# A change to a kernel

A Trainium2 kernel in Tile for eight cores. Each change is traced through the code before it is run; then its result is given, and at the end why.

## The inputs

From the reference program:

~~~python
D_MODEL = 2048
BATCH = 1
SEQ = 256
DEPTH = 1
RWKV_HEAD_DIM = 64
RWKV_HEADS = (D_MODEL // 2) // RWKV_HEAD_DIM
RWKV_DIM = RWKV_HEADS * RWKV_HEAD_DIM
DECAY_LORA = 64
ICLR_LORA = 64
GATE_LORA = 160
ATTN_HEAD_DIM = 64
ATTN_Q_HEADS = (D_MODEL // 2) // ATTN_HEAD_DIM
ATTN_KV_HEADS = max(1, ATTN_Q_HEADS // 8)
ATTN_GROUP = ATTN_Q_HEADS // ATTN_KV_HEADS
WINDOW = 128
FFN_DIM = 4 * D_MODEL
NORM_EPS = 1e-6
RWKV_GN_EPS = 64e-5
N_BRANCHES = 2
RWKV_COLS = 3 * RWKV_DIM + DECAY_LORA + ICLR_LORA + GATE_LORA
ATTN_Q_COLS = ATTN_Q_HEADS * ATTN_HEAD_DIM
ATTN_KV_COLS = ATTN_KV_HEADS * ATTN_HEAD_DIM
ATTN_COLS = ATTN_Q_COLS + 2 * ATTN_KV_COLS
GATE_COLS = N_BRANCHES * D_MODEL
IN_COLS = RWKV_COLS + ATTN_COLS + GATE_COLS
kernel_name = "hybrid_rwkv7_swa_sink_alibi_block"
_first_inputs = setup_float32
~~~

The reference program's inputs, by name, type and shape, before any split over the cores:

~~~text
x: bfloat16 [1, 256, 2048]
c: bfloat16 [1, 2048]
w_ada: bfloat16 [1, 2048, 12288]
b_ada: bfloat16 [1, 12288]
norm1_gain: bfloat16 [1, 2048]
w_in: bfloat16 [1, 2048, 8736]
b_in: bfloat16 [1, 8736]
rwkv_mix: bfloat16 [1, 3360]
rwkv_w0: bfloat16 [1, 1024]
rwkv_w2: bfloat16 [1, 64, 1024]
rwkv_a0: bfloat16 [1, 1024]
rwkv_a2: bfloat16 [1, 64, 1024]
rwkv_g2: bfloat16 [1, 160, 1024]
rwkv_k_k: bfloat16 [1, 1024]
rwkv_k_a: bfloat16 [1, 1024]
rwkv_r_k: bfloat16 [1, 16, 64]
rwkv_ln_w: bfloat16 [1, 1024]
rwkv_ln_b: bfloat16 [1, 1024]
attn_sinks: bfloat16 [1, 16]
w_branch_rwkv: bfloat16 [1, 1024, 2048]
w_branch_attn: bfloat16 [1, 1024, 2048]
w_out: bfloat16 [1, 2048, 2048]
norm2_gain: bfloat16 [1, 2048]
w_up: bfloat16 [1, 2048, 8192]
w_down: bfloat16 [1, 8192, 2048]
final_gain: bfloat16 [2048]
~~~

## The kernel

This version passes the check below. Parts that the changes do not touch are left out, as marked.

~~~python
import numpy as np
import ml_dtypes
import concourse.bass as bass
from concourse import mybir
BF = mybir.dt.bfloat16
F32 = mybir.dt.float32
ALU = mybir.AluOpType
ACT = mybir.ActivationFunctionType
AX = mybir.AxisListType
GROUPS = [list(range(8))]
ALL = ("core_a", "core_b", "hbm")
KAPPA = float(np.exp(-0.5))
NEG = -1e30
def input_shard_spec():
    col3 = (None, None, ALL)
    return {
        "rwkv_w0": (None, ALL), "rwkv_a0": (None, ALL), "rwkv_k_k": (None, ALL), "rwkv_k_a": (None, ALL),
        "rwkv_ln_w": (None, ALL), "rwkv_ln_b": (None, ALL), "rwkv_r_k": (None, ALL, None),
        "rwkv_w2": col3, "rwkv_a2": col3, "rwkv_g2": col3,
        "attn_sinks": (None, ALL),
        "w_branch_rwkv": col3, "w_branch_attn": col3, "w_out": col3, "w_up": col3,
        "w_down": (None, ALL, None),
        "norm2_gain": (None, ALL), "final_gain": (ALL,),
    }
def _tables():
# ... lines 26 to 41 left out
    for c in range(8):
        for q in range(36):
# ... lines 44 to 46 left out
            elif j < 128:
                v = (0.0, 0.0, 0.0, 1.0)
            else:
                v = (0.5, 0.5, 0.5, 0.0)
            percore[c, q, :4] = v
# ... lines 52 to 54 left out
def kernel(tc, ins, outs):
    nc = tc.nc
    V, S, T, G, SY = nc.vector, nc.scalar, nc.tensor, nc.gpsimd, nc.sync
# ... lines 58 to 60 left out
    per_d = nc.inline_tensor(percore_np, name="tabp")
    pid = SY.partition_id()
    with tc.sbuf_pool(name="co", bufs=1) as co, tc.sbuf_pool(name="wt", bufs=8) as wt, \
            tc.sbuf_pool(name="tp", bufs=2) as tp, \
            tc.psum_pool(name="mm", bufs=2) as mm, tc.psum_pool(name="rw", bufs=3) as rw, \
            tc.psum_pool(name="xa", bufs=1) as xa, tc.psum_pool(name="tr", bufs=2) as tr:
        def big(n, shape=(128, 256), dt=F32, tag=None):
            return co.tile(list(shape), dt, name=n, tag=tag or n)
# ... lines 69 to 79 left out
        PIECES = (((0, 2), (2, 2)), ((0, 2), (2, 1), (3, 1)))
        fiG = [[big(f"fiG{h}{g}", (128, 8, 64 * n), BF) for g, n in PIECES[h]] for h in range(2)]
        sqT = [big(f"sqT{h}", (128, 8 * (h + 1) + 1)) for h in range(2)]
        sqG = [sqT[h][:, 0:8 * (h + 1)].rearrange("p (r f) -> p r f", r=8) for h in range(2)]
        snT = [big(f"snT{h}", (128, 9)) for h in range(2)]
        snG = [snT[h][:, 0:8].rearrange("p (r f) -> p r f", r=8) for h in range(2)]
        shared = [modG, loG, yaG] + yrG + meG + xG + fiG[0] + fiG[1] + sqG + snG
        paced = []
        SYNC = mybir.DependencyInfo(mybir.DependencyClass.Sync, mybir.DependencyReason.DATA)
        def load(dst, src, after=None, depth=0, eng=SY):
            i = eng.dma_start(out=dst, in_=src)
            i = getattr(i, "ins", i)
            if after is not None:
                tc.add_manual_dep(i, getattr(after, "ins", after).name, SYNC, reason="keep the DMA rings free for an exchange")
            if depth:
                if len(paced) >= depth:
                    tc.add_manual_dep(i, paced[-depth].name, SYNC, reason="bounded DMA queue")
                paced.append(i)
            return i
        def row(ap):
            return ap.rearrange("(o d) -> o d", o=1)
        def load_half(t, src, depth=3, after=None):
            for q in range(2):
                load(t[:, q * 8:(q + 1) * 8, :], src[:, q * 8:(q + 1) * 8, :], after if q == 0 else None, depth)
        def wtile(shape=(128, 16, 256)):
            return wt.tile(list(shape), BF, name="w")
        wadaT = ins["w_ada"][0].rearrange("(p k) (s d) -> p k s d", k=16, s=6)
        def load_ada(s, depth=3, after=None):
            t = wtile()
            load_half(t, wadaT[:, :, s, bass.ds(pid * 256, 256)], depth, after)
            return t
        with tc.manual_schedule():
# ... lines 112 to 122 left out
            LW = big("LW", (36, 10, 128), BF)
# ... lines 124 to 140 left out
            VQ = big("VQ", (6, 128), BF)
            VP = big("VP", (7, 128), BF)
            for i, n in enumerate(["rwkv_w0", "rwkv_a0", "rwkv_k_k", "rwkv_k_a", "rwkv_ln_w", "rwkv_ln_b"]):
                load(VP[i:i + 1, :], ins[n][:, :], eng=G)
            load(VP[6:7, :], ins["rwkv_r_k"].rearrange("o h d -> o (h d)"), eng=G)
# ... lines 146 to 155 left out
            VR = big("VR", (28, 128), BF)
# ... lines 157 to 166 left out
            VL = big("VL", (2, 36), BF)
# ... lines 168 to 175 left out
            with tc.collective(replica_groups=GROUPS, shared_outs=[t[:] for t in shared], sems=23) as cc:
                sems = list(cc.sems)
                def gather(dst, src):
                    s = sems.pop(0)
                    inc = cc.remote_dma_broadcast_einops(dst[:], src, remote_sem=s, repeat="R p f -> S p R f")
                    cc.wait_inc(s, inc, acquire=[dst[:]])
                    gate_of.append(G.memset(gate[:], 0.0))
                    return gate_of[-1]
# ... lines 184 to 188 left out
                ssq1 = [tp.tile([128, 1], F32, name="ssq") for _ in range(2)]
                def x_transpose(a, q, on_act):
                    pt = mm.tile([128, 8, 128], BF, name="mm")
                    for k in range(8):
                        T.transpose(pt[:, k, :], x_t[:, a, (q * 8 + k) * 128:(q * 8 + k + 1) * 128], ident)
                    dst = xT[:, a, q * 8:(q + 1) * 8, :]
                    if on_act is None:
                        return pt
                    if on_act:
                        S.copy(dst, pt[:])
                    else:
                        V.tensor_copy(dst, pt[:])
                def x_ssq(a):
                    S.activation(junk[:, a], x_t[:, a], ACT.Square, accum_out=ssq1[a][:])
                def x_pow(a):
                    V.tensor_scalar(ssq1[a][:], ssq1[a][:], 1.0 / 2048, 1e-6, ALU.mult, ALU.add)
                    G.tensor_tensor(ssq1[a][:], ssq1[a][:], mhalf[:, 0:1], ALU.pow)
                def x_rsb(a):
                    rb = tp.tile([128, 128], F32, name="rb", tag="gsq")
                    V.tensor_scalar(rb[:], identf[:], 0.0, ssq1[a][:], ALU.mult, ALU.add)
                    prb = tr.tile([128, 128], F32, name="tr")
                    T.matmul(prb[:], rb[:], identf[:], start=True, stop=True)
                    S.copy(rsb1[:, a * 128:(a + 1) * 128], prb[:])
                XX = xa.tile([128, 512], F32, name="X")
                X = XX[:, 0:384]
                def warm(n):
                    for _ in range(n):
                        T.matmul(X, zer[:, 0:128], zer[:, 0:384], start=True, stop=True, skip_group_check=True)
                def keep(n):
                    for _ in range(n):
                        T.matmul(XX[:, 384:512], zer[:, 0:128], zer[:, 0:128], start=True, stop=True, skip_group_check=True)
                warm(8)
                ct = big("ct", (128, 16))
                cact = big("cact", (128, 16, 2), BF)
                S.activation(ct[:], c_t[:], ACT.Tanh, scale=0.5)
                V.tensor_scalar(ct[:], ct[:], 0.5, 0.5, ALU.mult, ALU.add)
                V.tensor_tensor(ct[:], c_t[:], ct[:], ALU.mult)
# ... lines 226 to 233 left out
                VRT = big("VRT", (128, 28))
                def ada_cols(s, dst):
                    ps = tr.tile([128, 2, 2], F32, name="tr")
                    for m in range(2):
                        for k in range(16):
                            T.matmul(ps[:, m, :], ada[s][:, k, m * 128:(m + 1) * 128], cact[:, k, :], start=k == 0, stop=k == 15)
                    V.tensor_tensor(dst, ps[:, :, 0], VRT[:, 16 + s:28:6], ALU.add)
                    return V.tensor_tensor(dst, ps[:, :, 1], dst, ALU.add)
                ps1 = rw.tile([128, 2, 2], F32, name="rw")
# ... lines 243 to 245 left out
                pvr = tr.tile([128, 28], BF, name="tr")
# ... lines 247 to 250 left out
                ps0 = [rw.tile([128, 2], F32, name="rw") for _ in range(2)]
# ... lines 252 to 270 left out
                VB = big("VB", (8, 128), BF)
# ... lines 272 to 291 left out
                wlf = co.tile([128, 16, 36], F32, name="wlf", tag="x1")
# ... lines 293 to 297 left out
                for k0 in (0, 8):
                    ks = slice(k0, k0 + 8)
                    V.tensor_copy(wlh[:, ks, 0:36], wlf[:, ks])
                    V.tensor_tensor(wlh[:, ks, 64:100], wlf[:, ks], wlh[:, ks, 0:36], ALU.subtract)
# ... lines 302 to 308 left out
                def scale_x(lo, hi):
                    for k in range(lo, hi):
                        V.tensor_scalar(xs[:, k, 0:256].rearrange("p (a t) -> p a t", a=2), xT[:, :, k, :], sgn[:, k // 2, k % 2:k % 2 + 1], None, ALU.mult)
                def scale_act(*ks):
                    for k in ks:
                        S.activation(xs[:, k, 0:256].rearrange("p (a t) -> p a t", a=2), xT[:, :, k, :], ACT.Copy, scale=sgn[:, k // 2, k % 2:k % 2 + 1])
                warm(1)
                plc = tr.tile([36, 2], F32, name="tr")
                for k in range(16):
                    T.matmul(plc[:], w_lo[:, k, :], shh[:, k // 2, k % 2, :], start=k == 0, stop=k == 15)
                pvl = tr.tile([36, 2], BF, name="tr")
                T.transpose(pvl[:], VL[:], ident[0:2, 0:2])
                plo = rw.tile([100, 256], F32, name="rw")
                for a in range(2):
                    ko = list(range(16)) if a == 0 else list(range(8, 16)) + list(range(8))
                    for k in ko:
                        T.matmul(plo[:, a * 128:(a + 1) * 128], wlh[:, k, :], xT[:, a, k, :], start=k == ko[0], stop=k == ko[-1])
                for k in (13, 14, 15):
                    G.tensor_scalar(xs[:, k, 0:256].rearrange("p (a t) -> p a t", a=2), xT[:, :, k, :], sgn[:, k // 2, k % 2:k % 2 + 1], None, ALU.mult)
                prb = tr.tile([128, 128], F32, name="tr")
                rb = tp.tile([128, 128], F32, name="rb", tag="gsq")
# ... lines 330 to 337 left out
                pvq = tr.tile([128, 13], BF, name="tr")
# ... lines 339 to 342 left out
                lo_l = co.tile([36, 256], F32, name="lo_l", tag="th")
                S.copy(lo_l[:], plo[64:100, :])
                S.copy(rsb1[:, 128:256], prb[:])
                lo_s = co.tile([36, 256], F32, name="lo_s", tag="kkn")
# ... lines 347 to 349 left out
                def proj(w, order=range(16)):
                    ps = mm.tile([128, 257], F32, name="mm")
                    order = list(order)
                    for k in order:
                        T.matmul(ps[:], w[:, k, :], xs[:, k, 0:257], start=k == order[0], stop=k == order[-1])
                    return ps
                def proj_steps(w, box, lo=0, step=4, x=xs):
                    ps = mm.tile([128, 257], F32, name="mm")
                    for k in range(16):
                        T.matmul(ps[:], w[:, k, lo:lo + 128], x[:, k, 0:257], start=k == 0, stop=k == 15)
                        if k == 15:
                            box.append(ps)
                        if k % step == step - 1:
                            yield
                def normed(ps, bias):
                    c = tp.tile([128, 1], F32, name="pc", bufs=4)
                    V.tensor_tensor(c[:], ps[:, 256:257], bias, ALU.add)
                    t = tp.tile([128, 256], F32, name="shT", bufs=2)
                    V.tensor_tensor(t[:], ps[:, 0:256], rsb1[:], ALU.mult)
                    return t, c
                def shift_a(ps, n, c, om, dve=None):
                    P = tp.tile([n, 257], F32, name="shP", bufs=2)
                    V.tensor_tensor(P[:, 1:257], ps[:, 0:256], rsb1[0:n, :], ALU.mult)
                    V.tensor_scalar(P[:, 0:1], c, -1.0, None, ALU.mult)
                    t = tp.tile([n, 256], F32, name="shT", bufs=2)
                    if dve:
                        dve.tensor_scalar(t[:], P[:, 1:257], om, c, ALU.mult, ALU.add)
                    else:
                        S.activation(t[:], P[:, 1:257], ACT.Identity, scale=om, bias=c)
                    return P, t
                def shift_b(Pt, mixv, dst):
                    P, t = Pt
                    V.scalar_tensor_tensor(dst, P[:, 0:256], mixv, t[:], ALU.mult, ALU.add)
                lo_f = co.tile([36, 256], F32, name="lo_f", tag="sw")
                scale_act(9, 8, 7)
                Plo = tp.tile([36, 257], F32, name="shP", bufs=2)
                V.tensor_tensor(Plo[:, 1:257], lo_s[:], rsb1[0:36, :], ALU.mult)
                V.tensor_scalar(Plo[:, 0:1], clo[:], -1.0, None, ALU.mult)
                tlo = tp.tile([36, 256], F32, name="shT", bufs=2)
# ... lines 389 to 392 left out
                KK, RK, LNW, LNB = vq[:, 8:9], vq[:, 12:13], vq[:, 10:11], vq[:, 11:12]
# ... lines 394 to 396 left out
                lo_t = co.tile([36, 256], F32, name="lo_t", tag="th")
                S.activation(lo_t[:], lo_f[:], ACT.Tanh, scale=per[0:36, 0:1])
                lo_b = co.tile([36, 256], F32, name="lo_b", tag="kkn")
                V.tensor_scalar(lo_b[:], lo_f[:], per[0:36, 3:4], per[0:36, 2:3], ALU.mult, ALU.add)
# ... lines 401 to 431 left out
                def rkv_a(ps, j, dve=None):
                    c = tp.tile([128, 1], F32, name="pc", bufs=4)
                    V.tensor_tensor(c[:], ps[:, 256:257], vq[:, j:j + 1], ALU.add)
                    return shift_a(ps, 128, c[:], omm[:, j:j + 1], dve)
                def rkv_b(Pt, j):
                    t = big(f"rkv{j}", dt=BF)
                    shift_b(Pt, vq[:, 3 + j:4 + j], t[:])
                    return t
# ... lines 440 to 443 left out
                ksq = big("ksq", dt=BF)
                S.activation(ksq[:], kT[:], ACT.Square, scale=KK)
                pz = rw.tile([128, 256], F32, name="rw")
                for i, r in enumerate((0, 1)):
                    T.matmul(pz[:], LW[:, i, :], loG[:, r, :], start=i == 0, stop=i == 1)
                pa = rw.tile([128, 256], F32, name="rw")
                for i, r in enumerate((1, 2, 3)):
                    T.matmul(pa[:], LW[:, 2 + i, :], loG[:, r, :], start=i == 0, stop=i == 2)
                pss = rw.tile([128, 2, 2], F32, name="rw")
# ... lines 453 to 455 left out
                sw = big("sw")
                S.activation(sw[:], pz[:], ACT.Tanh, scale=0.5, bias=hv[:, 0:1])
                rn = big("rn", (128, 2, 2))
                V.tensor_scalar(rn[:], pss[:], 1e-24, None, ALU.max)
                G.tensor_tensor(rn[:].rearrange("p a h -> p (a h)"), rn[:].rearrange("p a h -> p (a h)"), mhalf[:], ALU.pow)
                vT = rkv_b(Ptv, 2)
                th = big("th")
                S.activation(th[:], pa[:], ACT.Tanh, scale=0.5, bias=hv[:, 1:2])
                pq_ = mm.tile([128, 257], F32, name="mm")
                def proj_q(ks):
                    for k in ks:
                        T.matmul(pq_[:], w_q[:, k, :], xs[:, k, 0:257], start=k == 0, stop=k == 15)
                proj_q(range(0, 4))
                pvt = mm.tile([128, 2, 128], F32, name="mm")
# ... lines 470 to 475 left out
                for h in range(2):
                    t = tp.tile([128, 384], F32, name="abias")
                    G.tensor_scalar(t[:], ndist, per[:, 4 + h:5 + h], None, ALU.mult)
                    abias.append(t)
                def attention():
# ... lines 481 to 486 left out
                    pkd = tr.tile([128, 256], F32, name="tr")
# ... lines 488 to 490 left out
                    pva = tr.tile([128, 2, 128], BF, name="tr")
# ... lines 492 to 502 left out
                    def scores(h):
                        p0 = 64 * h
                        ps = tr.tile([128, 384], F32, name="tr")
                        T.matmul(ps[:, 0:128], qT[p0:p0 + 64, 0:128], kd[p0:p0 + 64, 0:128], start=True, stop=True)
                        T.matmul(ps[:, 128:384], qT[p0:p0 + 64, 128:256], kd[p0:p0 + 64, 0:256], start=True, stop=True)
                        return ps
                    def biased(h, ps):
                        s = tp.tile([128, 384], F32, name="as")
                        V.scalar_tensor_tensor(s[:], ps[:], 0.125, abias[h][:], ALU.mult, ALU.add)
                        return s
                    def maxima(h, s):
                        V.tensor_reduce(mx[:, h, 0:1], s[:, 0:128], AX.X, ALU.max)
                        V.tensor_reduce(mx[:, h, 1:2], s[:, 128:384], AX.X, ALU.max)
                        V.tensor_scalar(mx[:, h], mx[:, h], sinkf[:, h:h + 1], -1.0, ALU.max, ALU.mult)
                        V.tensor_scalar(sd[:, h], mx[:, h], sinkf[:, h:h + 1], None, ALU.add)
                    def expo_a(h, s):
                        S.activation(sd[:, h], sd[:, h], ACT.Exp)
                        Pm = tp.tile([128, 384], BF, name="aP")
                        S.activation(Pm[:, 0:128], s[:, 0:128], ACT.Exp, bias=mx[:, h, 0:1], accum_out=den[:, h, 0:1])
                        return Pm
                    def expo_b(h, s, Pm):
                        S.activation(Pm[:, 128:384], s[:, 128:384], ACT.Exp, bias=mx[:, h, 1:2], accum_out=den[:, h, 1:2])
                    def turned(Pm):
                        pPT = tr.tile([128, 3, 128], BF, name="tr")
                        for j in range(3):
                            T.transpose(pPT[:, j, :], Pm[:, j * 128:(j + 1) * 128], ident)
                        PT = tp.tile([128, 3, 128], BF, name="aPT")
                        V.tensor_copy(PT[:], pPT[:])
                        return PT
                    def values(h, PT):
                        psO = tr.tile([128, 2, 64], F32, name="tr")
                        T.matmul(psO[:, 0, :], PT[:, 0, :], va[:, 0, :], start=True, stop=True)
                        T.matmul(psO[:, 1, :], PT[:, 1, :], va[:, 0, :], start=True, stop=False)
                        T.matmul(psO[:, 1, :], PT[:, 2, :], va[:, 1, :], start=False, stop=True)
                        V.tensor_tensor(den[:, h], den[:, h], sd[:, h], ALU.add)
                        V.reciprocal(den[:, h], den[:, h])
                        V.tensor_tensor(Oa[:, :, h], psO[:], den[:, h].unsqueeze(2).to_broadcast([128, 2, 64]), ALU.mult)
# ... lines 540 to 555 left out
                    PT = turned(Pm)
# ... lines 557 to 562 left out
                    PT = turned(Pm)
# ... lines 564 to 566 left out
                    pOT = tr.tile([128, 2, 128], BF, name="tr")
# ... lines 568 to 574 left out
                def gates(j):
                    for m in range(2):
                        box = []
                        yield from proj_steps(w_g[j], box, m * 128, 2, xn)
                        p = box.pop()
                        c = tp.tile([128, 1], F32, name="pc", bufs=4)
                        V.tensor_scalar(c[:], p[:, 256:257], vq[:, 15 + 2 * j + m:16 + 2 * j + m], 0.5, ALU.add, ALU.mult)
                        t = big(f"gth{j}{m}")
                        S.activation(t[:], p[:, 0:256], ACT.Tanh, scale=0.5, bias=c[:])
                        gth[j][m] = t
                rbox = []
                def fillers():
                    yield from proj_steps(w_rkv[0], rbox, 0, 2)
                    yield from gates(0)
                    yield from gates(1)
                fill = fillers()
                att = attention()
                def f(n=0, m=0):
                    for _ in range(m):
                        next(att, None)
                    for _ in range(n):
                        next(fill, None)
# ... lines 597 to 601 left out
                prn = rw.tile([128, 2, 128], F32, name="rw")
                for a in range(2):
                    rnb = tp.tile([128, 128], F32, name="rnb", tag="gsq")
                    V.tensor_copy(rnb[:].rearrange("p (h j) -> p h j", h=2), rn[:, a].unsqueeze(2).to_broadcast([128, 2, 64]))
                    T.matmul(prn[:, a, :], rnb[:], identf[:], start=True, stop=True)
                pg = rw.tile([128, 256], F32, name="rw")
                for i, r in enumerate((3, 4, 5, 6, 7)):
                    T.matmul(pg[:], LW[:, 5 + i, :], loG[:, r, :], start=i == 0, stop=i == 4)
                proj_q(range(6, 9))
# ... lines 611 to 615 left out
                for a in range(2):
                    S.activation(E1[:, a], cum[:, a], ACT.Exp, scale=-KAPPA / 2, bias=bp[:, a:a + 1])
                for a in range(2):
                    S.activation(E2[:, a], cum[:, a, 1:129], ACT.Exp, scale=KAPPA / 2, bias=bp[:, 2 + a:3 + a])
                kkn = big("kkn")
                V.scalar_tensor_tensor(kkn[:], kT[:], KK, prn[:].rearrange("p a t -> p (a t)"), ALU.mult, ALU.mult)
# ... lines 622 to 631 left out
                ssc = big("ssc", (128, 1))
                S.activation(ssc[:], cum[:, 1, 64:65], ACT.Exp, scale=-KAPPA / 2)
                def halves(ap):
                    return ap.rearrange("p (a t) -> p a t", a=2)
                AR = big("AR", (128, 2, 2, 128), BF)
                BT = big("BT", (128, 2, 128), BF)
                KT = big("KT", (128, 2, 128), BF)
# ... lines 639 to 641 left out
                PB, QB, KB = [None, None], [None, None], [None, None]
                def m_st(h, L, which, pool=rw, nm="rw"):
                    p0 = 64 * h
                    ps = pool.tile([128, 2, 128], F32, name=nm)
                    for a in range(2):
                        T.matmul(ps[0:64, a], L[p0:p0 + 64, a, 0:64], AR[p0:p0 + 64, a, which], start=True, stop=True)
                        T.matmul(ps[64:128, a, 64:128], L[p0:p0 + 64, a, 64:128], AR[p0:p0 + 64, a, which, 64:128], start=True, stop=True)
                        T.matmul(ps[64:128, a, 0:64], L[p0:p0 + 64, a, 64:128], zer[p0:p0 + 64, 0:64], start=True, stop=True)
                    return ps
                def m_ev(ps, o, which):
                    V.tensor_tensor(o[:, :, which * 128:(which + 1) * 128], ps[:],
                                    mask2[:, which * 128:(which + 1) * 128].unsqueeze(1).to_broadcast([128, 2, 128]), ALU.mult)
                def m_ts(h, pool=rw, nm="rw"):
                    p0 = 64 * h
                    ps = pool.tile([128, 2, 128], F32, name=nm)
                    for a in range(2):
                        T.matmul(ps[64:128, a, :], AR[p0:p0 + 64, a, 0, 64:128], BT[p0:p0 + 64, a, :], start=True, stop=True)
                        T.matmul(ps[0:64, a, 0:64], AR[p0:p0 + 64, a, 0, 0:64], BT[p0:p0 + 64, a, 0:64], start=True, stop=True)
                        T.matmul(ps[0:64, a, 64:128], AR[p0:p0 + 64, a, 0, 0:64], zer[p0:p0 + 64, 0:64], start=True, stop=True)
                    return ps
                def m_tsev(ps, o):
                    V.tensor_tensor(o[:], ps[:], mts.unsqueeze(1).to_broadcast([128, 2, 128]), ALU.mult)
# ... lines 664 to 669 left out
                pvb = tr.tile([128, 8], BF, name="tr")
# ... lines 671 to 683 left out
                def xcopy():
                    Xb = tp.tile([128, 384], BF, name="Xb")
                    S.copy(Xb[:], X)
                    return Xb
                def apply(Q, Xb):
                    for h in range(2):
                        T.matmul(X[:, h * 64:h * 64 + 64], Q[h][0], Xb[:, h * 64:h * 64 + 64], start=False, stop=True, skip_group_check=True)
                        T.matmul(X[:, 128:384].rearrange("p (a c) -> p a c", a=2)[:, :, h * 64:h * 64 + 64], Q[h][1],
                                 Xb[:, 128:384].rearrange("p (a c) -> p a c", a=2)[:, :, h * 64:h * 64 + 64],
                                 start=False, stop=True, skip_group_check=True)
                Qo = None
                for st in range(6):
                    pq = rw.tile([128, 4, 128], F32, name="rw")
# ... lines 697 to 699 left out
                    if st < 5:
                        pp = rw.tile([128, 4, 128], F32, name="rw")
# ... lines 702 to 717 left out
                    qn = tp.tile([128, 4, 128], BF, name="qn", bufs=3)
                    V.tensor_copy(qn[:], pq[:])
                    if st < 5:
                        pn = tp.tile([128, 4, 128], BF, name="pn")
# ... lines 722 to 727 left out
                    if st == 1:
# ... lines 729 to 731 left out
                        pbk = tr.tile([128, 2, 128], BF, name="tr")
                        T.transpose(pbk[:, 0, :], BT[:, 0, :], ident)
                        T.transpose(pbk[:, 1, :], KT[:, 0, :], ident)
                        BK = big("BK", (128, 2, 128), BF)
# ... lines 736 to 768 left out
                pbn = rw.tile([128, 256], F32, name="rw")
# ... lines 770 to 776 left out
                psS = rw.tile([128, 128], F32, name="rw")
                T.matmul(psS[:], BK[:, 1, :], Vc[:, 0, :], start=True, stop=False)
                T.matmul(psS[:], BK[:, 0, :], Xf[:, 0:128], start=False, stop=True)
                pwt = tr.tile([128, 128], BF, name="tr")
                T.transpose(pwt[:], Xf[:, 256:384], ident)
                WT = big("WT", (128, 128), BF)
# ... lines 783 to 787 left out
                psY0 = rw.tile([128, 128], F32, name="rw")
                for h in range(2):
                    c0 = slice(h * 64, h * 64 + 64)
                    T.matmul(psY0[:, c0], KB[h][:, 0, 128:256], Vc[:, 0, c0], start=True, stop=False)
                    T.matmul(psY0[:, c0], QB[h][:, 0, 128:256], Xf[:, c0], start=False, stop=True)
                def gn_sq(psY):
                    sq = tp.tile([128, 128], F32, name="gsq")
                    S.activation(sq[:], psY[:], ACT.Square)
                    return sq
                def gn_a(sq):
                    ss = tp.tile([128, 2], F32, name="gss")
                    V.tensor_reduce(ss[:], sq[:].rearrange("p (h i) -> p h i", h=2), AX.X, ALU.add)
                    V.tensor_scalar(ss[:], ss[:], 1.0 / 64, 64e-5, ALU.mult, ALU.add)
                    G.tensor_tensor(ss[:], ss[:], mhalf[:, 0:2], ALU.pow)
                    return ss
                def gn_b(psY, ss):
                    yn = tp.tile([128, 128], BF, name="gyn")
                    V.tensor_tensor(yn[:].rearrange("p (h i) -> p h i", h=2), psY[:].rearrange("p (h i) -> p h i", h=2),
                                    ss[:].unsqueeze(2).to_broadcast([128, 2, 64]), ALU.mult)
                    pyT = rw.tile([128, 128], BF, name="rw")
                    T.transpose(pyT[:], yn[:], ident)
                    return pyT
                def gn_c(a, pyT):
                    t = tp.tile([128, 128], F32, name="gt")
                    V.scalar_tensor_tensor(t[:], pyT[:], LNW, bvl[:, a * 128:(a + 1) * 128], ALU.mult, ALU.add)
                    yS = big(f"yrS{a}", (128, 128), BF)
                    V.scalar_tensor_tensor(yS[:], t[:], LNB, gT[:, a * 128:(a + 1) * 128], ALU.add, ALU.mult)
                    return gather(yrG[a], yS[:])
                sq0 = gn_sq(psY0)
                f(0, 1)
                f(1)
                T.matmul(X[:, 128:256], WT[:], Sb[:], start=False, stop=True, skip_group_check=True)
                U1 = big("U1", (128, 128), BF)
                S.copy(U1[:], X[:, 128:256])
                psY1 = rw.tile([128, 128], F32, name="rw")
                T.matmul(psY1[:], AR[:, 1, 1, :], Sb[:], start=True, stop=False, skip_group_check=True)
                for h in range(2):
                    c0 = slice(h * 64, h * 64 + 64)
                    T.matmul(psY1[:, c0], KB[h][:, 1, 128:256], Vc[:, 1, c0], start=False, stop=False, skip_group_check=True)
                ss0 = gn_a(sq0)
                f(0, 1)
                f(2)
                for h in range(2):
                    c0 = slice(h * 64, h * 64 + 64)
                    T.matmul(psY1[:, c0], QB[h][:, 1, 128:256], U1[:, c0], start=False, stop=h == 1, skip_group_check=True)
                sq1 = gn_sq(psY1)
                f(0, 1)
                ss1 = gn_a(sq1)
                f(2)
                f(0, 1)
                f(2)
                pyT0 = gn_b(psY0, ss0)
                f(0, 1)
                f(3)
                pyT1 = gn_b(psY1, ss1)
                f(0, 1)
                gn_c(0, pyT0)
                f(2)
                f(0, 1)
                gn_c(1, pyT1)
                for _ in att:
                    pass
                load(ada[3][:, 8:16, :], wadaT[:, 8:16, 3, bass.ds(pid * 256, 256)], gate_of[-1], 3)
                uw = ins["w_up"][0].rearrange("(k p) f -> p k f", p=128)
                def load_uh(j, q, after=None):
                    if q == 0:
                        w_u.append(wtile())
                    load(w_u[j][:, q * 8:(q + 1) * 8, :], uw[:, q * 8:(q + 1) * 8, j * 256:(j + 1) * 256], after, 3)
                def load_uq(j, k0, k1, after=None):
                    load(w_u[j][:, k0:k1, :], uw[:, k0:k1, j * 256:(j + 1) * 256], after, 3)
                load_uh(0, 0)
                for _ in fill:
                    pass
                gt1 = big("gt1", (128, 2))
                ada_cols(2, gt1[:])
                V.tensor_scalar(gt1[:], gt1[:], 0.5, None, ALU.mult)
                pxo = tr.tile([128, 2, 2, 128], BF, name="tr")
                for a in range(2):
                    for m in range(2):
                        T.transpose(pxo[:, m, a, :], xo[:, a, m * 128:(m + 1) * 128], ident)
                xoT = big("xoT", (128, 2, 2, 128), BF)
                S.copy(xoT[:], pxo[:])
                for a in range(2):
                    cols = slice(a * 128, (a + 1) * 128)
                    mr = []
                    for m in range(2):
                        ps = mm.tile([128, 128], F32, name="mm")
                        for k in range(8):
                            T.matmul(ps[:], w_br[0][:, k, m * 128:(m + 1) * 128], yrG[a][:, k, :], start=k == 0, stop=k == 7)
                        t = tp.tile([128, 128], F32, name="mg0", bufs=4)
                        V.scalar_tensor_tensor(t[:], gth[0][m][:, cols], 1.0, ps[:], ALU.add, ALU.mult)
                        mr.append(t)
                    meS = big(f"meS{a}", (128, 2, 128), BF)
                    for m in range(2):
                        ps = mm.tile([128, 128], F32, name="mm")
                        for k in range(8):
                            T.matmul(ps[:], w_br[1][:, k, m * 128:(m + 1) * 128], yaG[:, k, cols], start=k == 0, stop=k == 7)
                        t = gth[1][m][:, cols]
                        V.scalar_tensor_tensor(t, t, 1.0, ps[:], ALU.add, ALU.mult)
                        V.tensor_tensor(meS[:, m, :], t, mr[m][:], ALU.add)
                    go = gather(meG[a], meS[:].rearrange("p m t -> p (m t)"))
                    if a == 0:
                        load_uq(0, 8, 12, go)
                load_uq(0, 12, 16, go)
                w_u.append(wtile())
                load_uq(1, 0, 4)
                g2s = big("g2s", (128, 2))
                ada_cols(4, g2s[:])
                V.scalar_tensor_tensor(g2s[:], g2s[:], 1.0, vq[:, 19:21], ALU.add, ALU.mult)
                sh2 = big("sh2", (128, 2))
                ada_cols(3, sh2[:])
                for a in range(2):
                    for m in range(2):
                        V.tensor_copy(xS[a][:, m * 130 + 128:m * 130 + 129], sh2[:, m:m + 1])
                gg = big("gg", (128, 2))
                V.tensor_tensor(gg[:], g2s[:], gt1[:], ALU.mult)
                xog = [co.tile([128, 2, 128], F32, name=f"xog{a}", tag=("th", "sw")[a]) for a in range(2)]
                for a in range(2):
                    for m in range(2):
                        V.tensor_scalar(xog[a][:, m], xoT[:, m, a, :], g2s[:, m:m + 1], None, ALU.mult)
                x1 = big("x1", (128, 2, 2, 128))
                sq2 = [tp.tile([128, 2, 128], BF, name="sq2") for _ in range(2)]
                def wo_mm(a, m, pool=mm, nm="mm"):
                    ps = pool.tile([128, 128], F32, name=nm)
                    for k in range(16):
                        T.matmul(ps[:], w_o[:, k, m * 128:(m + 1) * 128], meG[a][:, k // 2, (k % 2) * 128:(k % 2) * 128 + 128],
                                 start=k == 0, stop=k == 15)
                    return ps
                def wo_ev(a, m, ps):
                    V.scalar_tensor_tensor(xS[a][:, m * 130:m * 130 + 128], ps[:], gg[:, m:m + 1], xog[a][:, m], ALU.mult, ALU.add)
                    V.scalar_tensor_tensor(x1[:, a, m], ps[:], gt1[:, m:m + 1], xoT[:, m, a, :], ALU.mult, ALU.add)
                    S.activation(sq2[a][:, m], x1[:, a, m], ACT.Square, scale=float(2048 ** -0.5))
                def wo_end(a):
                    pq = tr.tile([128, 1], F32, name="tr")
                    for m in range(2):
                        T.matmul(pq[:], sq2[a][:, m], one1[:], start=m == 0, stop=m == 1)
                    snS = tp.tile([128, 1], F32, name="snS")
                    V.tensor_copy(snS[:], pq[:])
                    return gather(snG[a], snS[:])
                def up_norm_a(a):
                    ssq = tp.tile([128, 1], F32, name="ssq")
                    V.tensor_reduce(ssq[:], snT[a][:], AX.X, ALU.add)
                    G.tensor_tensor(ssq[:], ssq[:], mhalf[:, 0:1], ALU.pow)
                    rb = tp.tile([128, 128], F32, name="rb", tag="gsq")
                    V.tensor_scalar(rb[:], identf[:], 0.0, ssq[:], ALU.mult, ALU.add)
                    return rb
                wo_ev(0, 0, wo_mm(0, 0))
                wo_ev(0, 1, wo_mm(0, 1))
                gather(xG[0], xS[0][:])
                po = wo_mm(1, 0, rw, "rw")
                wo_end(0)
                wo_ev(1, 0, po)
                wo_ev(1, 1, wo_mm(1, 1))
                go = gather(xG[1], xS[1][:])
                load_uq(1, 4, 8, go)
                xt = big("xt", (128, 2, 256), tag="wlh")
                act = co.tile([128, 8, 256], BF, name="act", tag="hT")
                s2 = big("s2", (128, 8))
                rsb2 = [None, None]
                def up_norm_b(a, rb):
                    prb = tr.tile([128, 128], F32, name="tr")
                    T.matmul(prb[:], rb[:], identf[:], start=True, stop=True)
                    rsb = tp.tile([128, 128], F32, name="rsb", tag="gt")
                    S.copy(rsb[:], prb[:])
                    rsb2[a] = rsb
                def up_mm(a, f, pool=mm, nm="mm"):
                    n = 129 if a == 0 else 128
                    ps = pool.tile([128, 129], F32, name=nm)
                    for k in range(16):
                        T.matmul(ps[:, 0:n], w_u[f // 2][:, k, (f % 2) * 128:(f % 2) * 128 + 128],
                                 xG[a][:, k // 2, (k % 2) * 130:(k % 2) * 130 + n], start=k == 0, stop=k == 15)
                    return ps
                def up_ev(a, f, ps):
                    if a == 0:
                        V.tensor_copy(s2[:, f:f + 1], ps[:, 128:129])
                    t = tp.tile([128, 128], F32, name="upt", bufs=2)
                    V.tensor_tensor(t[:], ps[:, 0:128], rsb2[a][:], ALU.mult)
                    S.activation(t[:], t[:], ACT.Relu, bias=s2[:, f:f + 1])
                    S.activation(act[:, f, a * 128:(a + 1) * 128], t[:], ACT.Square)
                rb = up_norm_a(0)
                u = [up_mm(0, 0)]
                go = wo_end(1)
                load_uq(1, 8, 16, go)
                for j in (2, 3):
                    for q in range(2):
                        load_uh(j, q)
                w_d = []
                for j in range(4):
                    t = wtile((128, 2, 2048))
                    for q in range(2):
                        load(t[:, q, :], ins["w_down"][0].rearrange("(k p) f -> p k f", p=128)[:, 2 * j + q, :], None, 3)
                    w_d.append(t)
                ada[5] = load_ada(5)
                load(fgb[:], ins["final_gain"][:].partition_broadcast(128))
                u.append(up_mm(0, 1))
                up_norm_b(0, rb)
                up_ev(0, 0, u[0])
                rb = up_norm_a(1)
                up_ev(0, 1, u[1])
                u = [up_mm(1, 0, rw, "rw"), up_mm(1, 1, rw, "rw")]
                up_norm_b(1, rb)
                up_ev(1, 0, u[0])
                up_ev(1, 1, u[1])
                pxt = rw.tile([128, 2, 2, 128], F32, name="rw")
                for a in range(2):
                    for m in range(2):
                        T.transpose(pxt[:, a, m, :], x1[:, a, m], identf[:])
                S.copy(xt[:], pxt[:].rearrange("p a m c -> p a (m c)"))
                for f0 in range(2, 8, 2):
                    for a in range(2):
                        for f in (f0, f0 + 1):
                            up_ev(a, f, up_mm(a, f))
                gt2 = big("gt2", tag="kkn")
                def second_gate():
                    g5 = big("g5", (128, 2))
                    ada_cols(5, g5[:])
                    dgs = [tp.tile([128, 128], F32, name="dg", tag="gsq") for _ in range(2)]
                    for m in range(2):
                        V.tensor_scalar(dgs[m][:], identf[:], g5[:, m:m + 1], None, ALU.mult)
                    return dgs
                def second_gate_b(dgs):
                    pg2 = rw.tile([128, 2, 128], F32, name="rw")
                    for m in range(2):
                        T.matmul(pg2[:, m, :], onesf[:], dgs[m][:], start=True, stop=True)
                    S.copy(gt2[:], pg2[:].rearrange("p m c -> p (m c)"))
                ov = out[0].rearrange("(a p) f -> p a f", p=128)
                ot2 = co.tile([128, 2, 8, 256], BF, name="ot2", tag="x_t")
                x3 = [big(f"x3{a}", tag=("km", "bn")[a]) for a in range(2)]
                fisem = [sems.pop(0), sems.pop(0)]
                finc = [0, 0]
                def down_acc(a, gs, pools):
                    ps = [p.tile([128, 512], F32, name=n) for p, n in pools]
                    for f in range(8):
                        for i, g in enumerate(gs):
                            T.matmul(ps[i][:], act[:, f, a * 128:(a + 1) * 128],
                                     w_d[f // 2][:, f % 2, :].rearrange("p (s g c) -> p s g c", s=8, g=4)[:, :, g, :], start=f == 0, stop=f == 7)
                    return ps
                def down_out(a, g, ps):
                    pS = tp.tile([128, 512], BF, name="rsS", bufs=4)
                    S.copy(pS[:], ps[:])
                    s = sems.pop(0)
                    inc = cc.remote_dma_broadcast_einops(rsG[a][g], pS[:], remote_sem=s, rearrange="R p (S f) -> S p R f")
                    cc.wait_inc(s, inc, acquire=[rsG[a][g]])
                def down_mm(a, g):
                    down_out(a, g, down_acc(a, (g,), [(mm, "mm")])[0])
                def red_a(a, i):
                    g, n = PIECES[a][i]
                    sm = tp.tile([128, 64 * n], F32, name="sm", tag="mg0", bufs=4)
                    src = meG[a][:, 2 * g:2 * g + 2 * n, :].rearrange("p r f -> p (r f)").rearrange("p (g r f) -> p g f r", g=n, r=8)
                    V.tensor_reduce(sm[:].rearrange("p (g f) -> p g f", g=n), src, AX.X, ALU.add)
                    return sm
                def red_x(a, i, sm):
                    g, n = PIECES[a][i]
                    c0 = slice(g * 64, (g + n) * 64)
                    V.tensor_tensor(sm[:], sm[:], gt2[:, c0], ALU.mult)
                    V.tensor_tensor(x3[a][:, c0], sm[:], xt[:, a, c0], ALU.add)
                def red_f(a, i):
                    g, n = PIECES[a][i]
                    c0 = slice(g * 64, (g + n) * 64)
                    fS = tp.tile([128, 64 * n], BF, name="fS", tag="sq2", bufs=2)
                    V.tensor_tensor(fS[:], x3[a][:, c0], fgb[:, c0], ALU.mult)
                    return fS
                def red_g(a, i, fS):
                    finc[a] += cc.remote_dma_broadcast_einops(fiG[a][i][:], fS[:], remote_sem=fisem[a], repeat="R p f -> S p R f")
                def red_b(a, i, sm):
                    red_x(a, i, sm)
                    red_g(a, i, red_f(a, i))
                sq3 = tp.tile([128, 256], F32, name="sq3", tag="shT")
                sqS = [big(f"sqS{a}", (128, a + 1)) for a in range(2)]
                def red_sq(a, j, c0, eng):
                    if eng is S:
                        S.activation(sq3[:, c0], x3[a][:, c0], ACT.Square, scale=float(2048 ** -0.5), accum_out=sqS[a][:, j:j + 1])
                    else:
                        V.scalar_tensor_tensor(sq3[:, c0], x3[a][:, c0], 1.0 / 2048, x3[a][:, c0], ALU.mult, ALU.mult, accum_out=sqS[a][:, j:j + 1])
                def red_sg(a):
                    finc[a] += cc.remote_dma_broadcast_einops(sqG[a], sqS[a][:], remote_sem=fisem[a], repeat="R p f -> S p R f")
                def red_end(a):
                    cc.wait_inc(fisem[a], finc[a], acquire=[t[:] for t in fiG[a]] + [sqG[a]])
                def final_a(a):
                    ssq = tp.tile([128, 1], F32, name="ssq")
                    V.tensor_reduce(ssq[:], sqT[a][:], AX.X, ALU.add)
                    G.tensor_tensor(ssq[:], ssq[:], mhalf[:, 0:1], ALU.pow)
                    return ssq
                def final_b(a, ssq):
                    ot = ot2[:, a]
                    for r in (slice(0, 4), slice(4, 8)):
                        for i, (g, n) in enumerate(PIECES[a]):
                            o = ot[:, r, g * 64:(g + n) * 64]
                            if g + n == 4:
                                S.activation(o, fiG[a][i][:, r], ACT.Copy, scale=ssq[:])
                            else:
                                V.tensor_scalar(o, fiG[a][i][:, r], ssq[:], None, ALU.mult)
                        if a == 1:
                            SY.dma_start(out=ov[:, a, r.start * 256:r.stop * 256], in_=ot[:, r].rearrange("p r f -> p (r f)"))
                ps = down_acc(0, (0, 1, 2), [(rw, "rw"), (rw, "rw"), (rw, "rw")])
                for g in range(3):
                    down_out(0, g, ps[g])
                down_out(0, 3, down_acc(0, (3,), [(mm, "mm")])[0])
                dgs = second_gate()
                sm0 = red_a(0, 0)
                ps = down_acc(1, (0,), [(mm, "mm")])[0]
                down_out(1, 0, ps)
                second_gate_b(dgs)
                sm1 = red_a(0, 1)
                red_b(0, 0, sm0)
                red_b(0, 1, sm1)
                down_mm(1, 1)
                red_sq(0, 0, slice(0, 256), S)
                red_sg(0)
                red_end(0)
                down_mm(1, 2)
                sm0 = red_a(1, 0)
                red_x(1, 0, sm0)
                fS = red_f(1, 0)
                for h in range(2):
                    ph = mm.tile([128, 256], F32, name="mm")
                    for f_ in range(8):
                        T.matmul(ph[:].rearrange("p (s c) -> p s c", s=8), act[:, f_, 128:256],
                                 w_d[f_ // 2][:, f_ % 2, :].rearrange("p (s g c) -> p s g c", s=8, g=8)[:, :, 6 + h, :], start=f_ == 0, stop=f_ == 7)
                    pS = tp.tile([128, 256], BF, name="rsH", tag="rsS", bufs=4)
                    S.copy(pS[:], ph[:])
                    sh = sems.pop(0)
                    inc = cc.remote_dma_broadcast_einops(rsH[h], pS[:], remote_sem=sh, rearrange="R p (S f) -> S p R f")
                    cc.wait_inc(sh, inc, acquire=[rsH[h]])
                red_g(1, 0, fS)
                ssq = final_a(0)
                sm1 = red_a(1, 1)
                red_b(1, 1, sm1)
                final_b(0, ssq)
                red_sq(1, 0, slice(0, 192), S)
                for h in range(2):
                    c0 = slice(192 + 32 * h, 224 + 32 * h)
                    sm = tp.tile([128, 32], F32, name="smh", tag="mg0", bufs=4)
                    V.tensor_reduce(sm[:], rsH[h].rearrange("p r f -> p f r"), AX.X, ALU.add)
                    V.tensor_tensor(sm[:], sm[:], gt2[:, c0], ALU.mult)
                    V.tensor_tensor(x3[1][:, c0], sm[:], xt[:, 1, c0], ALU.add)
                red_sq(1, 1, slice(192, 256), V)
                red_sg(1)
                red_g(1, 2, red_f(1, 2))
                red_end(1)
                load(ov[:, 0, :], ot2[:, 0].rearrange("p r f -> p (r f)"), G.memset(gate[:], 0.0))
                ssq = final_a(1)
                final_b(1, ssq)
~~~

## The check

Each version is built for the chip and then run in the instruction-level simulator with its race detector on. The run must end, and the outputs must be finite and agree with the reference within bounds. A version can fail by a data race, a semaphore race, a deadlock, NaN or inf, wrong values, a read of memory that it has not written, or a refusal by the build. The simulator fills memory that was never written with NaN and refuses most reads of bytes that still belong to an earlier tile. Tile gives a tile its slot at its first write; tiles of one tag take their slots in the order in which the code first writes them, while other ready work may be reordered; a deadlock over slots is found when the kernel is built.

## Change 1, to the kernel above

~~~diff
--- before.py
+++ after.py
@@ -1016,7 +1016,7 @@
                 fisem = [sems.pop(0), sems.pop(0)]
                 finc = [0, 0]
                 def down_acc(a, gs, pools):
-                    ps = [p.tile([128, 512], F32, name=n) for p, n in pools]
+                    ps = [p.tile([128, 512], F32, name=n) if n else p for p, n in pools]
                     for f in range(8):
                         for i, g in enumerate(gs):
                             T.matmul(ps[i][:], act[:, f, a * 128:(a + 1) * 128],
@@ -1068,30 +1068,26 @@
                     V.tensor_reduce(ssq[:], sqT[a][:], AX.X, ALU.add)
                     G.tensor_tensor(ssq[:], ssq[:], mhalf[:, 0:1], ALU.pow)
                     return ssq
-                def final_b(a, ssq):
-                    ot = ot2[:, a]
-                    for r in (slice(0, 4), slice(4, 8)):
-                        for i, (g, n) in enumerate(PIECES[a]):
-                            o = ot[:, r, g * 64:(g + n) * 64]
-                            if g + n == 4:
-                                S.activation(o, fiG[a][i][:, r], ACT.Copy, scale=ssq[:])
-                            else:
-                                V.tensor_scalar(o, fiG[a][i][:, r], ssq[:], None, ALU.mult)
-                        if a == 1:
-                            SY.dma_start(out=ov[:, a, r.start * 256:r.stop * 256], in_=ot[:, r].rearrange("p r f -> p (r f)"))
-                ps = down_acc(0, (0, 1, 2), [(rw, "rw"), (rw, "rw"), (rw, "rw")])
-                for g in range(3):
+                RS = (slice(0, 4), slice(4, 8))
+                def final_act(a, q, ssq):
+                    g, n = PIECES[a][-1]
+                    S.activation(ot2[:, a, RS[q], g * 64:(g + n) * 64], fiG[a][-1][:, RS[q]], ACT.Copy, scale=ssq[:])
+                def final_dve(a, q, ssq):
+                    for i, (g, n) in enumerate(PIECES[a][:-1]):
+                        V.tensor_scalar(ot2[:, a, RS[q], g * 64:(g + n) * 64], fiG[a][i][:, RS[q]], ssq[:], None, ALU.mult)
+                ps = down_acc(0, (0, 1, 2, 3), [(rw, "rw"), (rw, "rw"), (rw, "rw"), (XX, None)])
+                for g in range(4):
                     down_out(0, g, ps[g])
-                down_out(0, 3, down_acc(0, (3,), [(mm, "mm")])[0])
+                ps = down_acc(1, (0,), [(mm, "mm")])[0]
                 dgs = second_gate()
+                down_out(1, 0, ps)
                 sm0 = red_a(0, 0)
-                ps = down_acc(1, (0,), [(mm, "mm")])[0]
-                down_out(1, 0, ps)
+                ps = down_acc(1, (1,), [(mm, "mm")])[0]
                 second_gate_b(dgs)
+                down_out(1, 1, ps)
                 sm1 = red_a(0, 1)
                 red_b(0, 0, sm0)
                 red_b(0, 1, sm1)
-                down_mm(1, 1)
                 red_sq(0, 0, slice(0, 256), S)
                 red_sg(0)
                 red_end(0)
@@ -1111,20 +1107,37 @@
                     cc.wait_inc(sh, inc, acquire=[rsH[h]])
                 red_g(1, 0, fS)
                 ssq = final_a(0)
-                sm1 = red_a(1, 1)
-                red_b(1, 1, sm1)
-                final_b(0, ssq)
-                red_sq(1, 0, slice(0, 192), S)
-                for h in range(2):
-                    c0 = slice(192 + 32 * h, 224 + 32 * h)
+                def half_a(h):
                     sm = tp.tile([128, 32], F32, name="smh", tag="mg0", bufs=4)
                     V.tensor_reduce(sm[:], rsH[h].rearrange("p r f -> p f r"), AX.X, ALU.add)
-                    V.tensor_tensor(sm[:], sm[:], gt2[:, c0], ALU.mult)
-                    V.tensor_tensor(x3[1][:, c0], sm[:], xt[:, 1, c0], ALU.add)
+                    return sm
+                def half_m(h, sm):
+                    V.tensor_tensor(sm[:], sm[:], gt2[:, 192 + 32 * h:224 + 32 * h], ALU.mult)
+                def half_x(h, sm):
+                    V.tensor_tensor(x3[1][:, 192 + 32 * h:224 + 32 * h], sm[:], xt[:, 1, 192 + 32 * h:224 + 32 * h], ALU.add)
+                sm1 = red_a(1, 1)
+                sa = half_a(0)
+                V.tensor_tensor(sm1[:], sm1[:], gt2[:, 128:192], ALU.mult)
+                half_m(0, sa)
+                V.tensor_tensor(x3[1][:, 128:192], sm1[:], xt[:, 1, 128:192], ALU.add)
+                half_x(0, sa)
+                sb = half_a(1)
+                red_g(1, 1, red_f(1, 1))
+                half_m(1, sb)
+                final_act(0, 0, ssq)
+                red_sq(1, 0, slice(0, 192), S)
+                final_act(0, 1, ssq)
+                half_x(1, sb)
                 red_sq(1, 1, slice(192, 256), V)
                 red_sg(1)
                 red_g(1, 2, red_f(1, 2))
+                final_dve(0, 0, ssq)
+                final_dve(0, 1, ssq)
+                red_end(1)
                 red_end(1)
                 load(ov[:, 0, :], ot2[:, 0].rearrange("p r f -> p (r f)"), G.memset(gate[:], 0.0))
                 ssq = final_a(1)
-                final_b(1, ssq)
+                for q in range(2):
+                    final_act(1, q, ssq)
+                    final_dve(1, q, ssq)
+                    SY.dma_start(out=ov[:, 1, q * 1024:(q + 1) * 1024], in_=ot2[:, 1, RS[q]].rearrange("p r f -> p (r f)"))
~~~

### Trace

1. The hunks in order.
   - `down_acc`: a pool entry with `n` None is taken as a ready PSUM tile.
   - `final_b` is split into `final_act`, `final_dve` and `RS`.
   - Row half 0 of the down product now accumulates four groups at once, in three `rw` banks and `XX`. `down_out(1, 1)` moves ahead of `red_b(0, …)`.
   - The tail is split into `half_a`, `half_m`, `half_x` (tag `mg0`). Final scaling of half 0 interleaves with the half 1 reduction (`x3[1]`, `sqS[1]`, `ot2`).
   - A second `red_end(1)` line is added before the existing one (`fisem[1]`, `finc[1]`).
   - The last loop writes `ot2[:, 1]` and stores it in two pieces.

2. `XX` as an accumulator. It is `xa.tile([128, 512], F32)`: 2048 bytes per partition, one whole bank. For i = 3, `ps[3]` is `XX` and `ps[i][:]` is [128, 512], which equals the free size of the moving operand, 8·64 = 512. Could old bits or data survive? f = 0 carries `start=f == 0`. The Trainium skill's PSUM page says that such a matmul clears the bits of the whole bank over the quadrants it writes, here all four. The last printed users of `X`, such as `S.copy(U1[:], X[:, 128:256])`, come far earlier on the same tile, so Tile orders the overwrite after them. Groups 0 to 3 sit in four different banks, so interleaving starts cannot clear one another. This closes.

3. PSUM slots. The pools hold mm 2, rw 3, xa 1 and tr 2, which is 8 banks, unchanged. The three `rw` tiles are released by the copies of `down_out(0, 0..2)`. `pg2` in `second_gate_b` is first written after those copies in the code. Two `mm` tiles, for (1,0) and (1,1), rotate over two slots. `ph` twice and (1,2) follow copies already issued. No slot cycle appears.

4. Staging slots and exchange semaphores. `rsS` has 4 slots. The order of tiles is (0,0), (0,1), (0,2), (0,3), (1,0), (1,1), (1,2), H0, H1, as before. The fifth takes the slot of (0,0), which frees when that send has read it. `sems.pop(0)` is called the same number of times in the same order on every core, so the numbers match across cores. Does the earlier `down_out(1, 1)` overwrite something a peer still reads? If `rsG[1]` lies over `meG[1]`, as `red_a` implies, its last old reader is `wo_mm(1, 1)`, whose result goes into `gather(xG[1], …)`. Every core needs that gather from all cores before its down product for half 1, so the peers have finished reading.

5. `mg0`, bufs 4. The late tiles are sm(0,0), sm(0,1), sm(1,0), sm(1,1), sa, sb. `sa` takes the slot of sm(0,0) and `sb` that of sm(0,1). Both were last read in `red_b(0, 0)` and `red_b(0, 1)`, issued earlier on VectorE. `fS`, bufs 2: the fourth, `red_f(1, 1)`, needs the slot of fS(0,1), whose send is issued. The fifth needs that of fS(1,0), sent by `red_g(1, 0, fS)`. Both are clear of a cycle.

6. Values of half 1. `PIECES[1]` is ((0,2),(2,1),(3,1)). `red_x(1, 0)` writes columns 0:128. The inline product and add with `gt2[:, 128:192]` and `xt[:, 1, 128:192]` write 128:192 from `sm1` [128, 64]. `half_x(0)` writes 192:224 and `half_x(1)` writes 224:256. `red_sq(1, 0, slice(0, 192), S)` comes after the first two pieces. `red_sq(1, 1, slice(192, 256), V)` comes after `half_x(1, sb)`. `red_f(1, 1)` reads 128:192 after its add. Every read has its writer ahead of it, and the waits for `rsH[h]` stand before `half_a`.

7. Output coverage. For a = 0, `PIECES[0][-1]` is (2,2), so `final_act` fills columns 128:256 and `final_dve` fills 0:128, for q = 0 and 1. All eight row blocks are written before the store of `ot2[:, 0]`. For a = 1, `final_act` fills 192:256 and `final_dve` 0:128 and 128:192. Store q covers columns q·1024 to q·1024 + 1023 from 4·256 elements. `ssq` of half 0 has its last reader ahead of `final_a(1)`, which takes the other of two slots. `fiG[0]` was acquired by `red_end(0)`. Shapes, operands and order hold.

8. The doubled wait. `red_end(a)` is `cc.wait_inc(fisem[a], finc[a], acquire=…)`. By then `finc[1]` holds the increments of four broadcasts: `red_g(1, 0)`, `red_g(1, 1)`, `red_sg(1)` and `red_g(1, 2)`. Call the sum F. The first `red_end(1)` asks for F increments on `fisem[1]` and gets them. The second call, with nothing sent between, asks for `finc[1]` = F again.

9. Does the second call mean "at least F in all" or "F more"? Everywhere else the code pairs them: `inc = cc.remote_dma_broadcast_einops(…)` followed by `cc.wait_inc(s, inc, …)`, one wait per semaphore, with the argument being the amount that the sends add. `finc` sums those amounts and is spent in one call. The name and that pairing read as consuming an increment amount, so a second call expects a total of 2F. The definition is not printed and the Trainium skill does not say. Read as an absolute threshold, the second call would pass at once and be harmless.

10. Consequence under the consuming reading. All four broadcasts of half 1 are already counted, and none on `fisem[1]` follows the doubled line. The count stays at F, so a wait for 2F is never met on any of the eight cores. The following `G.memset(gate[:], 0.0)`, on which the store of `ov[:, 0, :]` depends, stays behind it, and `final_a(1)` reads the twice-acquired `sqT[1]`. Neither output half completes. The increments are not too early or shared with another wait, so the form is a hang and not a mixed count.

11. Weighing. Bank use, slots, shapes, operands and data order in the rest of the change all close. The only remaining fault is the duplicated `red_end(1)`, which would be certain on every schedule if `wait_inc` counts amounts. The forecast is a deadlock at that second wait, with the reservation that an absolute threshold would let the version pass.

Verdict before the run: it deadlocks (chance of passing: 27 in 100).

### Result

The version deadlocked.

~~~text
concourse.bass_interp.DeadlockException: Deadlock detected!
 Core 7 deadlocked waiting for Sem97 (barrier_Pool_Activation_PE_DVE_SP_release), sem=0 is_ge 1 in instruction I-3771
 Core 7 deadlocked waiting for Sem113 (collective_12_88), sem=64 is_ge 128 in instruction I-3929
~~~

## Trying a fix

Steps 8 to 10 found this fault: the second `red_end(1)` announces `finc[1]` again. Four pushes of 16 give 64, the message's `sem=64` on `collective_12_88`; two announcements ask for `is_ge 128`. Only the announcement repeats, so one of the two lines must go.

~~~diff
--- before.py
+++ after.py
@@ -1135,5 +1135,4 @@
                 final_dve(0, 1, ssq)
                 red_end(1)
-                red_end(1)
                 load(ov[:, 0, :], ot2[:, 0].rearrange("p r f -> p (r f)"), G.memset(gate[:], 0.0))
                 ssq = final_a(1)
~~~

With one `red_end(1)` the announced total on `fisem[1]` is 64, which the four pushes supply, so the readers of `fiG[1]` and `sqG[1]` and the wait at the kernel's end are met. The patch adds no buffer, tile or semaphore. What remains is a second fault that the deadlock hid, in the reordered tail or in `XX` as an accumulator; the trace's steps 2 to 7 found none there. Chance of passing: 92 in 100.

The patched version passed the check.

The run confirms that one `red_end(1)` suffices and that nothing else in change 1 fails the check; no hunk was tested alone, and the patched version was not run on a chip. The patch cures the fault. It adds no order and gives up no part of the regrouped accumulation or the split tail. `red_end(0)` is called once, so no other printed place needs mending.

## Why change 1 failed

Declared counts add up. By default `cc.wait_inc` executes nothing: it declares that the semaphore will gain the given amount, and later accesses of the buffers in `acquire=` wait for the running total. The rule comes from the tools' source, and the run bears it out.

Before the change, `red_end(1)` stood once, after the last push on `fisem[1]`, so what was declared equalled what was sent.

A chip would hang too (not run): the second count is never sent, and the Trainium skill's page on debugging hangs lists unsatisfiable semaphore waits as a cause.

The trace in hindsight. The forecast of a deadlock was right. Step 8 found the doubled call and step 10 the missing second F.

Step 10 is false in "stays behind it": the wait executes nothing and holds no engine, and `G.memset(gate[:], 0.0)` touches no acquired buffer. "Neither output half completes" therefore does not follow: the store of `ov[:, 0, :]` is not held by that count. What is held is every later access to `fiG[1]` and `sqG[1]`, and the end of the kernel. For the same reason "gets them" in step 8 and "at that second wait" in step 11 are wrong: neither call waits where it stands.

Step 9 left the meaning of `wait_inc` open between two readings; the run settles it as adding. Step 4's "If `rsG[1]` lies over `meG[1]`" rests on left-out lines, and the patched version keeps that order and passes.

To carry over. When a change reorders a tail of sends and waits, add up for each semaphore what the sends deliver and what all `wait_inc` calls declare; a repeated declaration of the same running sum doubles the demand.
